# A change to a kernel

A Trainium2 kernel in raw Bass. Each change is traced through the code before it is run; then its result is given, and at the end why.

## The inputs

From the reference program:

~~~python
D_MODEL = 1024
BATCH = 1
SEQ = 256
DEPTH = 1
DEC_BATCH = 8
DEC_SEQ = 1
PAST_LEN = 2048
PAGE_SIZE = 128
N_BRANCH = 4
BR_WIDTH = D_MODEL // 2
N_GROUPS = 4
GROUP_CH = BR_WIDTH // N_GROUPS
CHUNK = 128
CONV_B_WIDTH = 3
POOL_WINDOWS = (2, 4, 8, 16)
POOL_STATE = max(POOL_WINDOWS) - 1
CONF_WIDTH = 31
N_EXPERTS = 64
TOP_K = 8
N_EXPERT_GROUPS = 8
TOPK_GROUPS = 4
D_EXPERT = D_MODEL // 4
D_SHARED = D_EXPERT
ROUTED_SCALE = 2.5
EPS = 1e-6
A_COLS = 2 * BR_WIDTH
B_COLS = 3 * BR_WIDTH
C_COLS = BR_WIDTH
D_COLS = 2 * BR_WIDTH
G_COLS = N_BRANCH * D_MODEL
IN_COLS = A_COLS + B_COLS + C_COLS + D_COLS + G_COLS
IN_SPLITS = (A_COLS, A_COLS + B_COLS, A_COLS + B_COLS + C_COLS, A_COLS + B_COLS + C_COLS + D_COLS)
kernel_name = "hybrid_gated_conv_pool_chunkmlp_moe_decoder_step"
~~~

The reference program's inputs, by name, type and shape:

~~~text
x_prompt: float32 [1, 256, 1024]
x_sample: float32 [8, 1, 1024]
state_conv: float32 [1, 8, 2, 512]
state_pool: float32 [1, 8, 15, 512]
state_conf: float32 [1, 8, 30, 512]
c_prompt: float32 [1, 1024]
c_sample: float32 [8, 1024]
ada_w: float32 [1, 1024, 6144]
ada_b: float32 [1, 6144]
norm1_g: float32 [1, 1024]
norm2_g: float32 [1, 1024]
w_in: float32 [1, 1024, 8192]
sgu_ln_g: float32 [1, 512]
sgu_ln_b: float32 [1, 512]
sgu_w: float32 [1, 4, 128, 128]
sgu_b: float32 [1, 4, 128]
conv_w: float32 [1, 3, 512]
pool_w: float32 [1, 4, 128, 128]
pool_scale: float32 [1, 512]
conf_w: float32 [1, 31, 512]
conf_b: float32 [1, 512]
conf_ln_g: float32 [1, 512]
conf_ln_b: float32 [1, 512]
w_branch: float32 [1, 4, 512, 1024]
w_out: float32 [1, 1024, 1024]
router_w: float32 [1, 1024, 64]
router_bias: float32 [1, 64]
e_gate: float32 [1, 64, 1024, 256]
e_up: float32 [1, 64, 1024, 256]
e_down: float32 [1, 64, 256, 1024]
s_gate: float32 [1, 1024, 256]
s_up: float32 [1, 1024, 256]
s_down: float32 [1, 256, 1024]
final_g: float32 [1024]
~~~

## The kernel

This version passes the check below. Parts that the changes do not touch are left out, as marked.

~~~python
from contextlib import ExitStack
import numpy as np
import concourse.bass as bass
from concourse import mybir
F32 = mybir.dt.float32
F32R = mybir.dt.float32r
I32 = mybir.dt.int32
BF16 = mybir.dt.bfloat16
ALU = mybir.AluOpType
ACT = mybir.ActivationFunctionType
AX = mybir.AxisListType
P = 128
D = 1024
KT = D // P
BR = D // 2
CT = BR // P
SEQ = 256
NS = 8
TOK = SEQ + NS
TILES = [(0, P), (P, P), (2 * P, NS)]
NC_ROWS = NS + 1
HC, HP, HF = 2, 15, 30
# ... lines 23 to 28 left out
BLK = 512
UNIT = BLK // 2
# ... lines 31 to 49 left out
MIX_ORDER = (2, 0, 1)
# ... lines 51 to 54 left out
def jobs_of_mixer():
    out = ["cT", ("ada_first", 0)] + [("hT", m) for m in range(KT // 2)] + ["hT_samples", "prow0", ("modT", 0)]
    for kind, j in BLOCKS:
# ... lines 58 to 66 left out
        elif kind == "win":
# ... lines 68 to 71 left out
            if half == 0:
                out.append(("ada", 4 + 2 * BR_ORDER.index(k)))
        elif kind == "br":
            n = BR_ORDER.index(j)
# ... lines 76 to 84 stand in the diff
JOB = {name: i for i, name in enumerate(JOBS)}
FIRST_BANK = (LIST_BANK - JOB["lists"]) % NBANK
def bank_of(name):
    return (JOB[name] + FIRST_BANK) % NBANK, JOB[name] // NBANK
# ... lines 89 to 101 left out
UNROLL = 4
# ... lines 103 to 113 left out
OVER_QUARTER = LARGE + FULL_GROUPS + 2 * LIGHT_GROUPS + 1
RANK_SCALE = float(1 << 20)
# ... lines 116 to 123 stand in the diff
SAMPLE_TILE = 32
SLOTF = 2 * KT * FE + 2 * D
LISTC = 6
TOK_HI = 256
def bass_decoder_step(nc, x_prompt, x_sample, state_conv, state_pool, state_conf, c_prompt, c_sample,
# ... lines 129 to 134 left out
    with ExitStack() as ctx:
# ... lines 136 to 143 left out
        def as_r(ap):
            return bass.AP(tensor=twins[ap.tensor.name], offset=ap.offset, ap=ap.ap)
        def sem(name):
            return ctx.enter_context(nc.semaphore(name))
        psum = ctx.enter_context(nc.psum_tensor("psum", [P, NBANK, 512], F32))
# ... lines 149 to 168 left out
        poolH = take(CT * NS * HP).rearrange("p (c s h) -> p c s h", c=CT, h=HP)
        confH = take(CT * NS * HF).rearrange("p (c s h) -> p c s h", c=CT, h=HF)
        x_sb = sb("x_sb", [P, 3, D])
        xn = sb_twin("xn", [P, 3, D])
        hT = sb_twin("hT", [P, KT, TOK])
        mod_room = sb_twin("mod_room", [P, 4 * D])
        mod = mod_room[0:NC_ROWS, :]
        bc = sb_twin("bc", [P, 4, D])
        mT = sb_twin("mT", [P, KT, TOK])
# ... lines 178 to 192 left out
        gate_col = sb("gate_col", [P, KT])
# ... lines 194 to 200 left out
        ident = sb("ident", [P, P])
# ... lines 202 to 233 left out
        zeros = sb("zeros", [P, P])
# ... lines 235 to 237 left out
        idx = sb("idx", [P, 3, 1], I32)
# ... lines 239 to 267 left out
        sums = xnf[:, 0:544].rearrange("p (a n) -> p a n", a=2)
        prod = xnf[:, 544:784].rearrange("p (s h) -> p s h", s=NS)
        stat = xnf[:, 0:2 * TOK].rearrange("p (a t) -> p a t", a=2)
        hT_hi = xnf[:, 784:784 + KT * TOK].rearrange("p (k t) -> p k t", k=KT)
        y_hi = early[:, AT_CGP:AT_CGP + CT * TOK].rearrange("p (c t) -> p c t", c=CT)
# ... lines 273 to 278 stand in the diff
        actT = hTf[:, 1024:1536].rearrange("p (b j c) -> p b j c", b=2, j=2)
        to_token = hTf[:, 1536:1536 + 2 * TOK].rearrange("p (a t) -> p a t", a=2)
        mTf = mT[:, :, :].rearrange("p k t -> p (k t)")
# ... lines 282 to 289 left out
        fing = bc[:, 1, :]
        oh = bc[:, 1, 0:6 * P].rearrange("p (b t c) -> p b t c", b=2, t=3)
        bank_full = [sem(f"bank_full{b}") for b in range(NBANK)]
        bank_free = [sem(f"bank_free{b}") for b in range(NBANK)]
# ... lines 294 to 300 stand in the diff
                   x_norm h_split v_ready ws_ready ld_param pooled_ready g2_rows dconv_ready sq_ready
                   y_split m_split sel_ready h_raw oh_ready list_done act_ready
# ... lines 303 to 306 left out
        S = {n: sem(n) for n in names}
        gathered = [sem(f"gathered{b}") for b in range(2)]
# ... lines 309 to 312 left out
        def await_full(eng, name):
            b, before = bank_of(name)
            eng.wait_ge(bank_full[b], before + 1)
            return psum[:, b, :]
        def free(ins, name):
            return ins.then_inc(bank_free[bank_of(name)[0]], 1)
        def await_freed(eng, name):
            b, before = bank_of(name)
            eng.wait_ge(bank_free[b], before + 1)
        def rows_of(i, t, n, a, b):
            return mod[0:n, i * D + a:i * D + b] if t == 2 else bc[0:n, i, a:b]
        def need(eng, sem_, value):
            if not isinstance(value, int) or value > 0:
                eng.wait_ge(sem_, value)
# ... lines 327 to 363 left out
        def rows_used(i, j):
            if isinstance(i, int) and i == 0:
                return ROWS_OF_FIRST_JOB[j]
# ... lines 367 to 376 stand in the diff
            return isinstance(i, int) and 0 < i <= LIGHT_GROUPS
        def place_of(i, j):
# ... lines 379 to 388 left out
        def buffer_of(i, s):
            return s % 2 if first_group(i) else 1 - s
        def next_sheet(i, j):
# ... lines 392 to 398 stand in the diff
                return 1 if s == 2 else 0
            if s == 1:
                return UNROLL * i
            return UNROLL * (i - 1) + (2 if isinstance(i, int) and i - 1 <= LIGHT_GROUPS else 1)
        def sums_at(i, j):
            return j == (UNROLL - 1 if first_group(i) else 1)
        def sums_before(i, j):
            if first_group(i):
                return 1 if j == UNROLL - 1 else 0
            return i + 1 if j else i
# ... lines 409 to 430 left out
        def _(sp):
            sp.dma_start(crow[0:NS], c_sample).then_inc(S["ld_c"], 16)
            sp.dma_start(crow[NS:NC_ROWS], c_prompt).then_inc(S["ld_c"], 16)
# ... lines 434 to 460 left out
            for i, u in enumerate(SPLIT):
# ... lines 462 to 471 left out
                if i >= FIRST_BRANCH:
# ... lines 473 to 477 left out
                    if 0 < n < 4 and at == 2:
                        await_full(sp, ("ada", 3 + 2 * n))
                        load_ada(4 + 2 * n)
                    if n < 4 and at == 5:
                        await_full(sp, ("ada", 4 + 2 * n))
                        load_ada(5 + 2 * n)
            await_full(sp, ("ada", 11))
# ... lines 485 to 487 left out
            for t0, p, a in ((0, P, 2), (SEQ, NS, 1)):
                sp.dma_start(y_odd[t0:t0 + p * a].rearrange("(p a) (b c) -> p (a b) c", p=p, c=P),
                             zeros[0:p, :].unsqueeze(1).to_broadcast([p, a * KT, P])).then_inc(S["tables_zero"], 16)
# ... lines 491 to 516 left out
            def reload(i, s):
# ... lines 518 to 521 left out
                pi, ps = (i if s else i - 1), (s - 1) % UNROLL
# ... lines 523 to 555 left out
            def link(ins):
                n_chain[0] += 1
                ins.then_inc(S["pool_chain"], 1)
                pool.wait_ge(S["pool_chain"], n_chain[0])
# ... lines 560 to 673 left out
        def _(pe):
            mm = nc.tensor.matmul
            def claim(name):
                b, before = bank_of(name)
                need(pe, bank_free[b], before)
                return psum[:, b, :]
            def full(ins, name):
                ins.then_inc(bank_full[bank_of(name)[0]], 1)
# ... lines 682 to 692 left out
            def turn(out, src, rows):
                return nc.tensor.transpose(out, src, ident[0:rows, 0:rows])
# ... lines 695 to 721 left out
            def ada(j):
# ... lines 723 to 857 left out
            def turn_h(t):
                t0, n = TILES[t]
                pe.wait_ge(S["h2_ready"], MIX_ORDER.index(t) + 1)
                for h in range(2):
                    out = claim(("h2T", t, h))
                    for k in range(4 * h, 4 * h + 4):
                        last = turn(out[:, (k % 4) * n:(k % 4 + 1) * n], xn[0:n, t, k:D:KT], n)
                    full(last, ("h2T", t, h))
            def mix(t, j, h, ks):
# ... lines 867 to 875 stand in the diff
                claim(("mix", t, 0))
            for ks in (range(CT), range(CT, KT)):
                for t in MIX_ORDER:
                    mix(t, 0, 0, ks)
            for t, j in MIX_JOBS:
                if j:
# ... lines 882 to 888 stand in the diff
                t0, n = TILES[t]
                for k in ks:
                    last = mm(out[0:n, t * NE:(t + 1) * NE], hT[:, k, t0:t0 + n], rtw[:, k, :], start=(k == 0), stop=(k == KT - 1))
                return last
            await_freed(pe, ("h2T", MIX_ORDER[0], 1))
            out = claim("logit_first")
# ... lines 895 to 900 stand in the diff
                await_freed(pe, ("h2T", MIX_ORDER[2], h))
                last = logits(out, MIX_ORDER[2], range(4 * h, 4 * h + 4))
            full(last, "logit")
            def shared_product(name, a, j, ks=range(KT)):
# ... lines 905 to 945 left out
            def token_list(i, j):
                e = UNROLL * i + j
                n = slots_of(i, j)
                pe.wait_ge(S["oh_ready"], e + 1)
                need(pe, S["lst_ready"], e)
                sorted_ = not (isinstance(i, int) and i == 0 and j < FIXED)
                hot, c = (oh_job, LISTC) if sorted_ else (oh, 2)
                for t in range(3):
                    rhs = (tab_job if sorted_ else tab)[:, t, :, :].rearrange("p e c -> p (e c)")
                    rhs = rhs[:, c * e:c * e + c] if isinstance(e, int) else rhs[:, bass.ds(c * e, c)]
                    last = mm(psum[0:n, LIST_BANK, 0:c], hot[:, j % 2, t, 0:n], rhs, start=(t == 0), stop=(t == 2))
                last.then_inc(S["list_done"], 1)
            def turn_rows(i, s, sums):
                g, at = sheet_of(i, s), buffer_of(i, s)
# ... lines 960 to 966 stand in the diff
            claim("lists")
            token_list(0, 0)
            shared_product("shared_gate", 0, 1, range(2))
            token_list(0, 1)
# ... lines 971 to 975 left out
            turn_rows(0, 0, 0)
            shared_product("shared_gate", 0, 1, range(4, 6))
            sort()
            shared_product("shared_gate", 0, 1, range(6, KT))
# ... lines 980 to 990 stand in the diff
                x, w = xgT[buffer_of(i, s)][:, :, at:at + rows_used(i, j)], w_gu[j]
                if ks[0] == 0:
                    pe.wait_ge(S["xgt_act"], sheet_of(i, s) + 1)
                    pe.wait_ge(S["xgt_dve"], sheet_of(i, s) + 1)
# ... lines 995 to 1001 stand in the diff
                            last = mm(psum[q * QUARTER:(q + 1) * QUARTER, j % 2, 0:P], x[:, k, :], w[:, k, 1 - q // 2, q % 2:FE:2],
                                      start=(k == 0), stop=(k == KT - 1), tile_position=(0, q * QUARTER))
                    elif rows_used(i, j) == CAP:
                        last = mm(psum[:, j % 2, :].rearrange("p (a f) -> p a f", a=2), x[:, k, :], w[:, k], start=(k == 0), stop=(k == KT - 1))
                    else:
                        mm(psum[HALF:CAP, j % 2, 0:FE], x[:, k, :], w[:, k, 0], start=(k == 0), stop=(k == KT - 1), tile_position=(0, HALF))
                        last = mm(psum[0:HALF, j % 2, 0:FE], x[:, k, :], w[:, k, 1], start=(k == 0), stop=(k == KT - 1), tile_position=(0, 0))
                if ks[-1] == KT - 1:
                    last.then_inc(S["up_done"], 1)
            def turn_act(i, j):
                e = UNROLL * i + j
                pe.wait_ge(S["act_ready"], e + 1)
                need(pe, S["actT_ready"], e)
                if rows_used(i, j) == QUARTER:
                    turn(psum[:, 2, 0:P], act[:, j % 2, 0:P], P).then_inc(S["tact_done"], 1)
                    return
                for h in range(2):
                    last = turn(psum[:, 2, h * P:(h + 1) * P], act[:, j % 2, h:FE:2], P)
                last.then_inc(S["tact_done"], 1)
            def down(i, j):
                e = UNROLL * i + j
                a, w = actT[:, j % 2], w_dn[j]
                pe.wait_ge(S["actT_ready"], e + 1)
                pe.wait_ge(down_full[j], 16 * (i + 1))
                in_last = isinstance(i, int) and i == LAST and j > 0
                if in_last:
                    pe.wait_ge(S["ys_act"], 2 * UNROLL * LAST + j)
                    pe.wait_ge(S["ys_dve"], 2 * UNROLL * LAST + j)
                else:
                    need(pe, S["ys_dve"], 2 * e - 1)
                if rows_used(i, j) == QUARTER:
                    for f in range(2):
                        for q in range(4):
                            if f == 0 and q == 2 and not in_last:
                                need(pe, S["ys_dve"], 2 * e)
                            last = mm(psum[q * QUARTER:(q + 1) * QUARTER, 3 + q // 2, 0:FE], a[:, f, 0:QUARTER], w[:, f, q * FE:(q + 1) * FE],
                                      start=(f == 0), stop=(f == 1), tile_position=(0, q * QUARTER))
                            if f and q % 2:
                                last.then_inc(S["down_done"], 1)
                elif rows_used(i, j) == CAP:
                    for h in range(2):
                        if h and not in_last:
                            need(pe, S["ys_dve"], 2 * e)
                        for f in range(2):
                            last = mm(psum[:, 3 + h, :], a[:, f, :], w[:, f, h * BLK:(h + 1) * BLK], start=(f == 0), stop=(f == 1))
                        last.then_inc(S["down_done"], 1)
                else:
                    if not in_last:
                        need(pe, S["ys_dve"], 2 * e)
                    for f in range(2):
                        left = mm(psum[HALF:CAP, 3, :], a[:, f, 0:HALF], w[:, f, 0:BLK], start=(f == 0), stop=(f == 1), tile_position=(0, HALF))
                        if f:
                            left.then_inc(S["down_done"], 1)
                        right = mm(psum[0:HALF, 4, :], a[:, f, 0:HALF], w[:, f, BLK:], start=(f == 0), stop=(f == 1), tile_position=(0, 0))
                    right.then_inc(S["down_done"], 1)
            def last_sum(a, t, h, first=False):
# ... lines 1058 to 1062 left out
            def sums(i):
# ... lines 1064 to 1069 left out
                pe.wait_ge(S["to_token_ready"], tokens)
                pe.wait_ge(S["ys_dve"], 2 * jobs)
                need(pe, S["sum_taken"], KT * i)
                pe.wait_ge(S["act_ready"], UNROLL * i + (UNROLL - 1 if first_group(i) else 1))
# ... lines 1074 to 1081 stand in the diff
                    for b, a in sheets:
                        for y in y_sheets[b]:
                            last = mm(out, as_r(y[:, c * P:(c + 1) * P]), as_r(to_token[:, a, :]),
                                      start=((b, a) == sheets[0] and y is y_sheets[b][0] and not shared_in(i)),
                                      stop=((b, a) == sheets[-1] and y is y_sheets[b][1]))
                    last.then_inc(S["sum_full"], 1)
            def turn_sums(t, h):
                pe.wait_ge(S["acc_gated"], h + 1)
# ... lines 1090 to 1092 left out
            def rows_ready(jobs):
                pe.wait_ge(S["ys_act"], 2 * UNROLL * LAST + jobs)
                pe.wait_ge(S["ys_dve"], 2 * UNROLL * LAST + jobs)
            def first_sums_of_large():
                rows_ready(1)
                pe.wait_ge(S["to_token_ready"], in_tokens(LAST, 0))
                for h in range(2):
                    turn_sums(0, h)
                    last_sum(0, 0, h)
# ... lines 1102 to 1107 stand in the diff
                       start=False, stop=False, tile_position=(0, p0))
            def last_sums():
# ... lines 1110 to 1117 stand in the diff
                    for h in range(2):
                        last_sum(1, t, h).then_inc(S["last_sum"], 1)
            def body(i, first=False, last=False):
# ... lines 1121 to 1154 stand in the diff
            body(1)
            for i in range(2, LOOP_FROM):
                body(i)
            with pe.Fori(LOOP_FROM, LAST) as i:
# ... lines 1159 to 1162 left out
            def extra(r, e, n):
# ... lines 1164 to 1171 left out
                last.then_inc(S["x_xt"], 1)
                pe.wait_ge(S["x_xgt"], n + 1)
                pe.wait_ge(S["x_w"], 48 * n + 48)
# ... lines 1175 to 1188 left out
        def _(ac):
            n_chain = [0]
            def link(ins):
                n_chain[0] += 1
                ins.then_inc(S["act_chain"], 1)
                ac.wait_ge(S["act_chain"], n_chain[0])
            def load(dst, src, name):
                ac.dma_start(dst, src).then_inc(S[name], 16)
            F = nc.scalar.activation
# ... lines 1198 to 1206 left out
            F(crow[:, :], crow[:, :], ACT.Silu).then_inc(S["c_silu"], 1)
            def row_norm(src_sem, value, done):
# ... lines 1209 to 1212 left out
                F(st[:, :, 1], st[:, :, 0], ACT.Sqrt, scale=1.0 / D, bias=epsc[:, 0:1]).then_inc(done, 1)
# ... lines 1214 to 1216 left out
            def split_until(end):
                for m in range(n_split[0], min(end, 2 * len(SPLIT))):
# ... lines 1219 to 1231 left out
                    F(as_r(high(u, q)), low(u, q), ACT.Copy).then_inc(S["w_hi"], 1)
# ... lines 1233 to 1235 left out
            def h_high(k):
                ac.wait_ge(S["h_prompt"], k + 1)
                ac.wait_ge(S["h_ready"], k + 1)
                F(as_r(hT_hi[:, k, :]), hT[:, k, :], ACT.Copy).then_inc(S["h_hi"], 1)
# ... lines 1240 to 1246 left out
            for half in range(2):
                split_until(2 * half + 1)
                ac.wait_ge(S["g1_ready"], half + 1)
                for k in range(4 * half, 4 * half + 4):
                    await_freed(ac, ("hT", k // 2))
                    F(hT[:, k, 0:SEQ], hT[:, k, 0:SEQ], ACT.Identity, scale=G1[:, k, NS:NC_ROWS], bias=S1[:, k, NS:NC_ROWS]).then_inc(S["h_prompt"], 1)
# ... lines 1253 to 1267 left out
            def state_rows(name, rows, h, prompt, sample):
# ... lines 1269 to 1272 left out
                ac.dma_start(sample[0, :, h - 1, :], rows[h:h + NS, :]).then_inc(S["st_stored"], 16)
            z_out(1, ACT.Gelu, lambda c: v_cols[:, c, :], None)
            z_out(7, ACT.Sigmoid, lambda c: tmpT[:, c, :], None)
            for c in range(CT):
                while_pe_on("win", 6, c // 2, c % 2)
                if c == 1:
                    ac.wait_ge(S["v_mean"], 1)
                    F(st[:, :, 6], st[:, :, 5], ACT.Sqrt, bias=epsc[:, 0:1]).then_inc(S["v_std"], 1)
# ... lines 1281 to 1284 left out
            ac.dma_start(chunk_v_s[0, :, 0, :], v_sb[0:NS, 2, :]).then_inc(S["v_stored"], 16)
# ... lines 1286 to 1291 left out
            def split_y(n, k):
# ... lines 1293 to 1298 left out
                elif k != 2:
                    ac.wait_ge(S["ya_ready" if k == 0 else "yd_ready"], CT)
# ... lines 1301 to 1307 stand in the diff
                else:
                    await_freed(ac, "cmean")
                    F(tmpT[:, :, :], dcv[:, :, :], ACT.Square).then_inc(S["sq_ready"], 1)
                for d in range(KT):
# ... lines 1312 to 1319 left out
                    if n == 3 and d == 3:
                        ac.wait_ge(S["dn_ready"], 1)
                        for c in range(CT):
                            F(ybr[:, 3, c, :], dcv[:, c, :], ACT.Silu, scale=col(c, R_CLNG), bias=col(c, R_CLNB)).then_inc(S["yd_ready"], 1)
# ... lines 1324 to 1330 left out
            def h2_out(t):
                t0, n = TILES[t]
                for h in range(2):
                    b = await_full(ac, ("h2T", t, h))
                    free(F(hT[:, 4 * h:4 * h + 4, t0:t0 + n], b[:, 0:4 * n].rearrange("p (k c) -> p k c", k=4), ACT.Copy), ("h2T", t, h))
            for m, t in enumerate(MIX_ORDER):
# ... lines 1337 to 1339 left out
                F(st[0:n, t, 1:2], st[0:n, t, 0:1], ACT.Sqrt, scale=1.0 / D, bias=epsc[0:n, 0:1]).then_inc(S["x2_sq"], 1)
# ... lines 1341 to 1343 left out
            def scores(name, tiles):
                b = await_full(ac, name)
                for t in tiles:
                    n = TILES[t][1]
                    last = F(sc[0:n, t, :], b[0:n, t * NE:(t + 1) * NE], ACT.Sigmoid)
                free(last, name)
# ... lines 1350 to 1355 stand in the diff
            def rows_out(i, s):
                ac.wait_ge(S["xt_done"], sheet_of(i, s) + 1)
                need(ac, S["up_done"], jobs_before_buffer(i, s))
                F(xgT[buffer_of(i, s)][:, 0:4, :], psum[:, 5, :].rearrange("p (k c) -> p k c", k=4), ACT.Copy).then_inc(S["xgt_act"], 1)
            def act_out(i, j):
# ... lines 1361 to 1365 left out
                F(actT[:, j % 2, :, 0:n], psum[:, 2, 0:at].rearrange("p (h c) -> p h c", h=2)[:, :, 0:n], ACT.Copy).then_inc(S["actT_ready"], 1)
            def gate_out(i, j):
# ... lines 1368 to 1370 left out
                ac.wait_ge(S["up_done"], e + 1)
                need(ac, S["act_ready"], e - 1)
                F(silu[0:n, j % 2, 0:width], psum[CAP - n:CAP, j % 2, 0:width], ACT.Silu).then_inc(S["silu_ready"], 1)
            def y_out(i, j):
# ... lines 1375 to 1377 left out
                if not first_group(i):
                    ac.wait_ge(S["sum_full"], KT * (i + 1))
                elif j > 1:
                    ac.wait_ge(S["sum_full"], KT)
                for h in range(2):
                    ac.wait_ge(S["down_done"], 2 * e + 1 + h)
# ... lines 1384 to 1390 left out
            def raw_out(j):
                e = UNROLL * LAST + j
                n, a, rows = rows_used(LAST, j), min(j, 1), rows_at(LAST, j)
                ac.wait_ge(S["down_done"], 2 * e + 1)
                if n == QUARTER:
                    for q in range(4):
                        if q == 2:
                            last.then_inc(S["bank3_copied"], 1)
                            ac.wait_ge(S["down_done"], 2 * e + 2)
                            ac.wait_ge(S["bank4_gated"], j + 1)
                        last = F(raw_rows[rows, a, q * FE:(q + 1) * FE], psum[q * n:(q + 1) * n, 3 + q // 2, 0:FE], ACT.Copy)
                else:
                    F(raw_rows[rows, a, 0:BLK], psum[CAP - n:CAP, 3, :], ACT.Copy).then_inc(S["bank3_copied"], 1)
                    ac.wait_ge(S["down_done"], 2 * e + 2)
                    ac.wait_ge(S["bank4_gated"], j + 1)
                    last = F(raw_rows[rows, a, BLK:D], psum[0:n, 4, :], ACT.Copy)
                last.then_inc(S["ys_act"], 1)
            def body(i, first=False, last=False):
                for j in range(UNROLL):
                    prev = not (first and j == 0)
                    pi, pj = (i if j else i - 1), (j - 1) % UNROLL
# ... lines 1412 to 1416 left out
                    if last and j:
                        raw_out(pj)
                    elif prev:
                        y_out(pi, pj)
            shared_silu(0)
# ... lines 1422 to 1427 stand in the diff
                body(i)
            with ac.Fori(LOOP_FROM, LAST) as i:
# ... lines 1430 to 1434 left out
            def extra(r, e, n):
                ac.wait_ge(S["x_gu"], n + 1)
                F(silu[:, 0, :], psum[:, 0, 0:FE], ACT.Silu).then_inc(S["x_silu"], 1)
                ac.wait_ge(S["x_tact"], n + 1)
                F(actT[:, 0], psum[:, 2, 0:2 * P].rearrange("p (h c) -> p h c", h=2), ACT.Copy).then_inc(S["x_actT"], 1)
            extra_passes(ac, longest, extra, finish=lambda: ac.wait_ge(S["x_added"], 1))
            F(sqrt_first[:], epsc[:], ACT.Sqrt)
            for m, t in enumerate(FINAL_ORDER):
# ... lines 1443 to 1445 left out
                F(st[0:n, t, 1:2], st[0:n, t, 0:1], ACT.Sqrt, scale=1.0 / D, bias=epsc[0:n, 0:1]).then_inc(S["fin_sq"], 1)
        @block.vector
        def _(ve):
# ... lines 1449 to 1454 left out
            def link(ins):
                ve.wait_ge(S["dve_chain"], mark(ins))
# ... lines 1457 to 1477 left out
            def lows_until(end):
                for m in range(n_low[0], min(end, 2 * len(SPLIT))):
                    u, q = SPLIT[m // 2], m % 2
                    ve.wait_ge(S["w_hi"], m + 1)
                    V.tensor_tensor(as_r(low(u, q)), low(u, q), as_r(high(u, q)).bitcast(F32), ALU.subtract).then_inc(S["w_lo"], 1)
# ... lines 1483 to 1485 left out
            def ada_out(j):
                b = await_full(ve, ("ada", j))
# ... lines 1488 to 1493 left out
            def first_mod_out(half):
# ... lines 1495 to 1502 left out
                b = await_full(ve, ("modT", half))[:, 0:2 * P].rearrange("p (a q r) -> p a q r", a=2, q=CT)[:, :, :, 0:NC_ROWS]
# ... lines 1504 to 1509 left out
            def h_low(k):
                ve.wait_ge(S["h_hi"], k + 1)
                V.tensor_tensor(as_r(hT[:, k, :]), hT[:, k, :], as_r(hT_hi[:, k, :]).bitcast(F32), ALU.subtract).then_inc(S["h_split"], 1)
            def h_samples(k):
# ... lines 1514 to 1516 left out
                V.tensor_tensor(hT[:, k, SEQ:TOK], hT[:, k, SEQ:TOK], S1[:, k, 0:NS], ALU.add).then_inc(S["h_ready"], 1)
# ... lines 1518 to 1559 left out
            def pooled(c):
# ... lines 1561 to 1579 left out
                V.scalar_tensor_tensor(ybr[:, 2, c, SEQ:], part, 1.0 / win, new, ALU.mult, ALU.subtract).then_inc(S["pooled_ready"], 1)
# ... lines 1581 to 1657 left out
            for c in range(CT):
                b = await_full(ve, ("pw", c))
                free(V.tensor_scalar(ybr[:, 2, c, :], b[:, 0:TOK], col(c, R_PSC), None, ALU.mult), ("pw", c))
# ... lines 1661 to 1667 stand in the diff
                    conf_taps(h)
                next_tap[0] += n
            for n, k in enumerate(BR_ORDER):
# ... lines 1671 to 1673 left out
                for d in range(KT):
# ... lines 1675 to 1677 left out
                    if d == (5 if n == 3 else 2):
                        ve.wait_ge(S["y_hi_ready"], n + 1)
                        V.tensor_tensor(as_r(ybr[:, k]), ybr[:, k], as_r(y_hi).bitcast(F32), ALU.subtract).then_inc(S["y_split"], 1)
                    if n == 3 and d == 2:
                        await_freed(ve, "cvar")
                        link(V.reciprocal(stat[:, 1, :], stat[:, 0, :]))
                        V.tensor_tensor(dcv[:, :, :], dcv[:, :, :], stat[:, 1:2, :].to_broadcast([P, CT, TOK]), ALU.mult).then_inc(S["dn_ready"], 1)
                    if d == 3:
                        if n == 0:
                            ve.wait_ge(S["ld_mod2"], 16)
                        ada_out(4 + 2 * n)
                        if n in (1, 2):
# ... lines 1690 to 1695 stand in the diff
                for d in range(KT):
                    b = await_full(ve, ("pr", k, d))
                    await_freed(ve, ("zg", k, d))
                    to = mT if n == 0 else sg
                    free(V.tensor_tensor(to[:, d, :], b[:, 0:TOK], sg[:, d, :], ALU.mult), ("pr", k, d))
                    if d == 3:
                        ada_out(5 + 2 * n)
                        if n == 2:
                            await_freed(ve, ("ada", 9))
                            V.scalar_tensor_tensor(mod[:, 2 * D:3 * D], mod[:, 2 * D:3 * D], 1.0, bc[0:NC_ROWS, 2, :], ALU.add, ALU.mult).then_inc(S["g2_rows"], 1)
                    if d % 2 == 0:
                        continue
                    if n:
                        await_freed(ve, ("pr", k, d))
                        ins = V.tensor_tensor(mT[:, d - 1:d + 1, :], mT[:, d - 1:d + 1, :], sg[:, d - 1:d + 1, :], ALU.add)
# ... lines 1711 to 1721 left out
            ve.wait_ge(S["rows_spread"], 3 * 16)
            for t, j in MIX_JOBS:
                t0, n = TILES[t]
# ... lines 1725 to 1731 stand in the diff
                    continue
                ve.wait_ge(S["x2_ready"], X2_AT[t])
                mark(V.tensor_tensor(xn[0:n, t, :], x_sb[0:n, t, :], rows_of(2, t, n, 0, D), ALU.mult))
                ve.wait_ge(S["x2_sq"], m + 1)
                link(V.reciprocal(st[0:n, t, 2:3], st[0:n, t, 1:2]))
                V.scalar_tensor_tensor(xn[0:n, t, :], xn[0:n, t, :], st[0:n, t, 2:3], rows_of(1, t, n, 0, D), ALU.mult, ALU.add).then_inc(S["h2_ready"], 1)
            def by_group(ap):
                return ap.rearrange("p t (g e) -> p t g e", g=NG)
            def route(ts):
# ... lines 1741 to 1770 left out
                V.tensor_tensor(sel[:, ts], sel[:, ts], valid[:, ts].unsqueeze(2).to_broadcast([P, n, NE]), ALU.mult).then_inc(S["sel_ready"], 1)
            await_freed(ve, "logit_first")
# ... lines 1773 to 1807 left out
            def list_out(i, j):
                e = UNROLL * i + j
                ve.wait_ge(S["list_done"], e + 1)
                n, m = slots_of(i, j), rows_used(i, j)
                b = psum[0:n, LIST_BANK, :]
                place = idx[rows_at(i, j), place_of(i, j)[0], :]
                if not first_group(i):
                    ve.wait_ge(S["token_taken"], i)
                    ve.wait_ge(S["act_ready"], e - 3)
                if first_group(i) and j < FIXED:
                    V.tensor_scalar(place, b[0:m, 0:1], BIG, None, ALU.add)
                    V.tensor_copy(gcol[0:n, j, :], b[:, 1:2]).then_inc(S["lst_ready"], 1)
                else:
                    V.tensor_scalar(place, b[0:m, 0:1], b[0:m, 1:2], BIG, ALU.add, ALU.add)
                    V.tensor_scalar(gcol[0:n, j, :], b[:, 2:3], b[:, 3:4], b[:, 4:5], ALU.add, ALU.add).then_inc(S["lst_ready"], 1)
            def rows_unused(s):
                return V.tensor_scalar(idx[HALF + QUARTER:CAP, s, :], zeros[HALF + QUARTER:CAP, 0:1], BIG, None, ALU.add)
            def take_tokens(i):
                ve.wait_ge(S["lst_ready"], UNROLL * i + UNROLL)
                if not first_group(i):
                    ve.wait_ge(S["to_token_ready"], in_tokens(i - 1, 2 if isinstance(i, int) and i == 1 else 1))
                n = 3 if first_group(i) else 2
                V.tensor_copy(token_of[:, 0:n], idx[:, 0:n, :].rearrange("p s a -> p (s a)")).then_inc(S["token_taken"], 1)
            def rows_out(i, s):
                ve.wait_ge(S["xt_done"], sheet_of(i, s) + 1)
                need(ve, S["up_done"], jobs_before_buffer(i, s))
                V.tensor_copy(xgT[buffer_of(i, s)][:, 4:8, :], psum[:, 6, :].rearrange("p (k c) -> p k c", k=4)).then_inc(S["xgt_dve"], 1)
# ... lines 1835 to 1864 left out
            def gated_out(j):
                e = UNROLL * LAST + j
                n, a, rows = rows_used(LAST, j), min(j, 1), rows_at(LAST, j)
                ve.wait_ge(S["down_done"], 2 * e + 2)
                ve.wait_ge(S["sum_full"], KT * (LAST + 1))
# ... lines 1870 to 1876 left out
                last.then_inc(S["bank4_gated"], 1)
                ve.wait_ge(S["bank3_copied"], j + 1)
# ... lines 1879 to 1884 left out
            def sheet_to_tokens(i, s, rounded=True):
                ve.wait_ge(S["token_taken"], i + 1)
                a = s % 2
                V.tensor_scalar(as_r(to_token[:, a, :]) if rounded else to_token[:, a, :], token_order, token_of[:, s:s + 1], None,
                                ALU.is_equal).then_inc(S["to_token_ready"], 1)
            def add_sums(i):
                for c in range(KT):
                    ve.wait_ge(S["sum_full"], KT * i + c + 1)
                    out = psum[:, sum_bank(c), 0:TOK]
                    if first_group(i):
                        V.tensor_copy(accT[:, c, :], out).then_inc(S["sum_taken"], 1)
                    else:
                        V.tensor_tensor(accT[:, c, :], accT[:, c, :], out, ALU.add).then_inc(S["sum_taken"], 1)
# ... lines 1898 to 1925 left out
            def body(i, first=False, last=False):
                for j in range(UNROLL):
                    prev = not (first and j == 0)
# ... lines 1929 to 1937 stand in the diff
                        for s in range(2):
# ... lines 1939 to 1943 left out
                    if not first and j == 2:
                        for s in range(2):
# ... lines 1946 to 1974 stand in the diff
                    V.tensor_tensor(accT[:, a, 0:SEQ], accT[:, a, 0:SEQ], gate_col[:, a].unsqueeze(2).to_broadcast([P, 4, SEQ]), ALU.mult).then_inc(S["acc_gated"], 1)
# ... lines 1976 to 1990 left out
            rows_out(0, 0)
            sort_out()
            shared_act(1)
# ... lines 1994 to 1999 stand in the diff
            for i in range(2, LOOP_FROM):
                body(i)
            with ve.Fori(LOOP_FROM, LAST) as i:
# ... lines 2003 to 2015 left out
            def extra(r, e, n):
# ... lines 2017 to 2023 left out
                ve.wait_ge(S["x_xt"], n + 1)
# ... lines 2025 to 2030 left out
            def add_extra():
                ve.wait_ge(S["x_fin"], 3 * 16)
                for t, (t0, n) in enumerate(TILES):
                    V.tensor_tensor(fin_extra[0:n, t], fin_extra[0:n, t], rows_of(3, t, n, 0, D), ALU.mult).then_inc(S["x_gated"], 1)
                    ve.wait_ge(S["x_gated"], t + 1)
                    last = V.tensor_tensor(x_sb[0:n, t, :], x_sb[0:n, t, :], fin_extra[0:n, t], ALU.add)
                last.then_inc(S["x_added"], 1)
                ve.wait_ge(S["x_added"], 1)
            ve.wait_ge(S["dve_chain"], n_chain[0])
            for m, t in enumerate(FINAL_ORDER):
                n = TILES[t][1]
                for h in range(2):
                    a = slice(h * BLK, (h + 1) * BLK)
                    ve.wait_ge(S["last_sum"], 2 * m + h + 1)
# ... lines 2045 to 2085 left out
~~~

## The check

Each version is built for the chip and then run in the instruction-level simulator with its race detector on. The run must end, and the outputs must be finite and agree with the reference within bounds. A version can fail by a data race, a semaphore race, a deadlock, NaN or inf, wrong values, a read of memory that it has not written, or a refusal by the build. The simulator fills memory that was never written with NaN and refuses most reads of bytes that still belong to an earlier tile.

## Change 1, to the kernel above

~~~diff
--- before.py
+++ after.py
@@ -76,9 +76,9 @@
             out += [("pr", j, d) for d in range(4)] + [("ada", 5 + 2 * n)] + [("pr", j, d) for d in range(4, KT)]
     for t, j in MIX_JOBS:
         out.append(("mix", t, j))
-        if (t, j) == (0, 1):
+        if (t, j) == (1, 0):
             out += [("h2T", 2, h) for h in range(2)]
-    out += [("h2T", 0, h) for h in range(2)] + ["logit_first"] + [("h2T", MIX_ORDER[-1], h) for h in range(2)]
+    out += [("h2T", 0, h) for h in range(2)] + ["logit_first", "gateT"] + [("h2T", MIX_ORDER[-1], h) for h in range(2)]
     out += ["logit", ("shared_gate", 0), ("shared_up", 0), ("shared_gate", 1), ("shared_up", 1), "sort_turn", "sort", "slot", "order", "lists"]
     return out
 JOBS = jobs_of_mixer()
@@ -116,8 +116,7 @@
 LAST = NE // UNROLL - 1
 LOOP_FROM = LIGHT_GROUPS + 2
 SHARED_IN = {1: (0,), 2: (1,)}
-GATE_COLUMNS_AT = (2, 0)
-GATE_COLUMNS = 3 * P
+SUM_BANKS = (5, 6, 0, 5, 6, 0, 5, 0)
 SHEETS = 2 * LAST + 3
 LAST_BANKS = ((5, 6), (0, 1))
 SAMPLE_BANK = LIST_BANK
@@ -273,6 +272,7 @@
         m_hi = sg
         v_cols = sg[:, 0:CT, :]
         squares = early[:, AT_CGP:AT_CGP + D]
+        m_samples = poolH.rearrange("p c s h -> p (c s h)")[:, 0:KT * (SAMPLE_TILE + NS)].rearrange("p (k m) -> p k m", k=KT)
         spare_hi = [early[:, AT_GLUP:AT_GLUP + KT * UNIT], early[:, AT_YBR1:AT_YBR1 + KT * UNIT]]
         silu = hTf[:, 0:512].rearrange("p (b f) -> p b f", b=2)
         act = hTf[:, 512:1024].rearrange("p (b f) -> p b f", b=2)
@@ -294,7 +294,7 @@
         ring_full = [sem(f"ring_full{s}") for s in range(RING)]
         ada_full = [sem(f"ada_full{s}") for s in range(KT)]
         names = """cnt_ready ld_c ya_ready v_stored row_out rows_spread sh_load ld_mod2 consts tables_zero x2_sq
-                   sh_down_load h2_stored up_done down_done x_xt x_w tokens_in to_token_ready bank3_copied bank4_gated sum_full sum_taken token_taken gate_turned gate_col acc_gated last_sum x_fin x_gated x_added
+                   sh_down_load h2_stored up_done down_done x_xt x_w tokens_in to_token_ready bank3_copied bank4_gated sum_full sum_taken token_taken acc_gated last_sum x_fin x_gated x_added
                    fin_ready out_done pool_chain ld_stage wg_masked states_done w_hi w_lo h2_ready
                    lst_ready xt_done dma_may_go ys_act ys_dve x2_ready
                    ld_fin x_idx x_gat x_y x_sc st_stored c_silu
@@ -367,10 +367,10 @@
             return (ROWS_OF_LIGHT_JOB if isinstance(i, int) and i <= LIGHT_GROUPS else ROWS_OF_JOB)[j]
         def shared_in(i):
             return SHARED_IN.get(i, ()) if isinstance(i, int) else ()
-        def gate_columns_at(i, j):
-            return isinstance(i, int) and (i, j) == GATE_COLUMNS_AT
         def sum_bank(c):
-            return (5, 6, 0)[c % 3]
+            return SUM_BANKS[c]
+        def sum_ahead(c):
+            return max((b + 1 for b in range(c) if SUM_BANKS[b] == SUM_BANKS[c]), default=0)
         def first_group(i):
             return isinstance(i, int) and i == 0
         def light_group(i):
@@ -392,7 +392,7 @@
             if j == UNROLL - 1:
                 return None if isinstance(i, int) and i == LAST else (i + 1, 0)
             if first_group(i):
-                return ((0, 1), (0, 2), None)[j]
+                return (0, 2) if j == 1 else None
             return (i, 1) if j == (1 if light_group(i) else 0) else None
         def jobs_before_buffer(i, s):
             if first_group(i):
@@ -867,9 +867,18 @@
                 t0, n = TILES[t]
                 w = parts("out", j, h)
                 out = psum[0:n, bank_of(("mix", t, j))[0], h * UNIT:(h + 1) * UNIT].rearrange("p (q n) -> p q n", q=2)
+                if t == 2:
+                    both = psum[0:SAMPLE_TILE + NS, bank_of(("mix", t, j))[0], h * UNIT:(h + 1) * UNIT].rearrange("p (q n) -> p q n", q=2)
+                    for k in ks:
+                        if (j, h) == (0, 0):
+                            pe.wait_ge(S["m_split"], k + 1)
+                        if k:
+                            mm(out, as_r(m_samples[:, k, 0:NS]), w[1][:, k], start=False, stop=False)
+                        last = mm(both, as_r(m_samples[:, k, :]), w[0][:, k], start=(k == 0), stop=(k == KT - 1))
+                        if not k:
+                            last = mm(out, as_r(m_samples[:, k, 0:NS]), w[1][:, k], start=False, stop=False)
+                    return last
                 for k in ks:
-                    if (t, j, h) == (2, 0, 0):
-                        pe.wait_ge(S["m_split"], k + 1)
                     last = mm3(out, [as_r(m_hi[:, k, t0:t0 + n]), as_r(mT[:, k, t0:t0 + n])], [x[:, k] for x in w], start=(k == 0), stop=(k == KT - 1))
                 return last
             for t in MIX_ORDER:
@@ -882,7 +891,7 @@
                     claim(("mix", t, j))
                     mix(t, j, 0, range(KT))
                 full(mix(t, j, 1, range(KT)), ("mix", t, j))
-                if (t, j) == (0, 1):
+                if (t, j) == (1, 0):
                     turn_h(2)
             turn_h(0)
             def logits(out, t, ks):
@@ -895,6 +904,11 @@
             logits(out, MIX_ORDER[0], range(KT))
             await_freed(pe, ("h2T", MIX_ORDER[1], 1))
             full(logits(out, MIX_ORDER[1], range(KT)), "logit_first")
+            await_freed(pe, ("ada", 11))
+            out = claim("gateT")
+            for c in range(KT):
+                last = turn(out[:, c * NC_ROWS:(c + 1) * NC_ROWS], mod[:, 3 * D + c * P:3 * D + (c + 1) * P], NC_ROWS)
+            full(last, "gateT")
             turn_h(MIX_ORDER[2])
             out = claim("logit")
             for h in range(2):
@@ -960,7 +974,7 @@
                 pe.wait_ge(gathered[at], 16 * (1 + s // 2 if first_group(i) else i + 1 + s))
                 need(pe, S["xgt_act"], g)
                 need(pe, S["xgt_dve"], g)
-                need(pe, S["sum_taken"], KT * sums)
+                need(pe, S["sum_taken"], KT * sums - 1)
                 for k in range(KT):
                     last = turn(psum[:, 5 + k // 4, (k % 4) * P:(k % 4 + 1) * P], xg[at][:, k:D:KT], P)
                 last.then_inc(S["xt_done"], 1)
@@ -980,11 +994,6 @@
             shared_product("shared_up", 1, 1)
             await_freed(pe, ("shared_up", 0))
             await_freed(pe, ("shared_gate", 1))
-            def gate_columns():
-                pe.wait_ge(S["rows_spread"], 4 * 16)
-                for c in range(KT):
-                    last = mm(psum[:, 2, GATE_COLUMNS + c:GATE_COLUMNS + c + 1], bc[:, 3, c * P:(c + 1) * P], ident[:, 0:1], start=True, stop=True)
-                last.then_inc(S["gate_turned"], 1)
             def up(i, j, ks):
                 e = UNROLL * i + j
                 s, at = place_of(i, j)
@@ -995,7 +1004,7 @@
                     pe.wait_ge(gu_full[j], 32 * (i + 1))
                     need(pe, S["act_ready"], e - 1)
                     if j == 2 and not first_group(i) or first_group(i - 1) and j == 0:
-                        pe.wait_ge(S["sum_taken"], KT * sums_before(i, j) - 2)
+                        pe.wait_ge(S["sum_taken"], KT * sums_before(i, j))
                 for k in ks:
                     if rows_used(i, j) == QUARTER:
                         for q in range(4):
@@ -1074,8 +1083,8 @@
                 if shared_in(i):
                     pe.wait_ge(S["sh_down_load"], 16)
                 for c in range(KT):
-                    if c > 2:
-                        pe.wait_ge(S["sum_taken"], KT * i + c - 2)
+                    if sum_ahead(c):
+                        pe.wait_ge(S["sum_taken"], KT * i + sum_ahead(c))
                     out = psum[:, sum_bank(c), 0:TOK]
                     for f in shared_in(i):
                         mm(out, sh_dn[:, f, c * P:(c + 1) * P], sh_actT[:, f, :], start=(f == shared_in(i)[0]), stop=False)
@@ -1102,6 +1111,7 @@
                 pe.wait_ge(S["lst_ready"], NE)
                 for h in range(2):
                     last_sum(0, 2, h, first=True)
+            def turn_samples():
                 for c in range(KT):
                     p0 = SAMPLE_TILE * (c // 4)
                     mm(psum[p0:p0 + NS, SAMPLE_BANK, (c % 4) * P:(c % 4 + 1) * P], accT[:, c, SEQ:TOK], ident[:, :],
@@ -1110,8 +1120,9 @@
                 turn_act(LAST, UNROLL - 1)
                 pe.wait_ge(S["act_ready"], NE)
                 turn_sums(1, 1)
+                down(LAST, UNROLL - 1)
                 last_sum(0, 1, 1)
-                down(LAST, UNROLL - 1)
+                turn_samples()
                 rows_ready(UNROLL)
                 pe.wait_ge(S["to_token_ready"], in_tokens(LAST, 1))
                 for t in FINAL_ORDER:
@@ -1121,34 +1132,32 @@
                 for j in range(UNROLL):
                     prev = not (first and j == 0)
                     pi, pj = (i if j else i - 1), (j - 1) % UNROLL
-                    up(i, j, range(4))
-                    if prev:
-                        if gate_columns_at(pi, pj):
-                            pe.wait_ge(S["gate_col"], 1)
-                        turn_act(pi, pj)
-                    else:
+                    if not prev:
+                        up(i, j, range(2))
                         for name in (("shared_up", 1), "sort_turn", "sort"):
                             await_freed(pe, name)
                         token_list(0, 2)
-                    up(i, j, range(4, KT))
-                    if not prev:
+                        up(i, j, range(2, 4))
+                        turn_rows(0, 1, 0)
+                        up(i, j, range(4, 6))
                         token_list(0, 3)
+                        up(i, j, range(6, KT))
+                    else:
+                        up(i, j, range(4))
+                        turn_act(pi, pj)
+                        up(i, j, range(4, KT))
+                    if not last:
+                        token_list(i + 1, j)
                     if sums_at(i, j):
                         sums(i)
                     if next_sheet(i, j):
                         turn_rows(*next_sheet(i, j), sums_before(i, j))
-                    if not last and j == UNROLL - 1:
-                        token_list(i + 1, j)
                     if last and j == UNROLL - 1:
                         pe.wait_ge(S["act_ready"], NE - 1)
                         turn_sums(1, 0)
                         last_sum(0, 1, 0)
                     if prev:
                         down(pi, pj)
-                    if not last and j < UNROLL - 1:
-                        token_list(i + 1, j)
-                    if gate_columns_at(i, j):
-                        gate_columns()
                     if last and j == 2:
                         first_sums_of_large()
             body(0, first=True)
@@ -1301,7 +1310,8 @@
                 F(as_r(y_hi), ybr[:, k], ACT.Copy).then_inc(S["y_hi_ready"], 1)
             def merged_high(q):
                 ac.wait_ge(S["mrg_ready"], q + 1)
-                F(as_r(m_hi[:, 2 * q:2 * q + 2, :]), mT[:, 2 * q:2 * q + 2, :], ACT.Copy).then_inc(S["m_hi_ready"], 1)
+                F(as_r(m_samples[:, 2 * q:2 * q + 2, 0:NS]), mT[:, 2 * q:2 * q + 2, SEQ:TOK], ACT.Copy)
+                F(as_r(m_hi[:, 2 * q:2 * q + 2, 0:SEQ]), mT[:, 2 * q:2 * q + 2, 0:SEQ], ACT.Copy).then_inc(S["m_hi_ready"], 1)
             for n, k in enumerate(BR_ORDER):
                 if n < 3:
                     split_y(n, k)
@@ -1350,6 +1360,8 @@
             scores("logit_first", MIX_ORDER[:2])
             h2_out(MIX_ORDER[2])
             scores("logit", MIX_ORDER[2:])
+            b = await_full(ac, "gateT")
+            free(F(gate_col[:], b[:, 0:KT * NC_ROWS].rearrange("p (c r) -> p c r", r=NC_ROWS)[:, :, NS], ACT.Copy), "gateT")
             def shared_silu(j):
                 b = await_full(ac, ("shared_gate", j))
                 free(F(sh_silu[:, j, :], b[:, 0:TOK], ACT.Silu), ("shared_gate", j))
@@ -1422,6 +1434,7 @@
             rows_out(0, 0)
             shared_silu(1)
             await_full(ac, ("shared_up", 1))
+            rows_out(0, 1)
             body(0, first=True)
             body(1)
             for i in range(2, LOOP_FROM):
@@ -1661,7 +1674,8 @@
             def merged_low(q):
                 d = 2 * q
                 ve.wait_ge(S["m_hi_ready"], q + 1)
-                V.tensor_tensor(as_r(mT[:, d:d + 2, :]), mT[:, d:d + 2, :], as_r(m_hi[:, d:d + 2, :]).bitcast(F32), ALU.subtract).then_inc(S["m_split"], 2)
+                V.tensor_tensor(as_r(m_samples[:, d:d + 2, SAMPLE_TILE:]), mT[:, d:d + 2, SEQ:TOK], as_r(m_samples[:, d:d + 2, 0:NS]).bitcast(F32), ALU.subtract)
+                V.tensor_tensor(as_r(mT[:, d:d + 2, 0:SEQ]), mT[:, d:d + 2, 0:SEQ], as_r(m_hi[:, d:d + 2, 0:SEQ]).bitcast(F32), ALU.subtract).then_inc(S["m_split"], 2)
             next_tap = [0]
             def more_taps(n):
                 for h in range(next_tap[0], next_tap[0] + n):
@@ -1690,6 +1704,8 @@
                             more_taps(1)
                 if n in (1, 2):
                     more_taps(1)
+                if n == 1:
+                    V.tensor_copy(as_r(m_samples[:, :, NS:SAMPLE_TILE]), zeros[:, 0:SAMPLE_TILE - NS].unsqueeze(1).to_broadcast([P, KT, SAMPLE_TILE - NS]))
                 if n == 2:
                     ve.wait_ge(S["dve_chain"], n_chain[0])
                     ve.sem_inc(S["dconv_ready"], 1)
@@ -1725,7 +1741,12 @@
                 m = MIX_ORDER.index(t)
                 b = await_full(ve, ("mix", t, j))
                 a = slice(j * BLK, (j + 1) * BLK)
-                free(V.tensor_tensor(xn[0:n, t, a], b[0:n, :], rows_of(0, t, n, a.start, a.stop), ALU.mult), ("mix", t, j))
+                if t == 2:
+                    link(V.tensor_copy(xn[0:n, t, a], b[SAMPLE_TILE:SAMPLE_TILE + n, :]))
+                    link(V.tensor_tensor(xn[0:n, t, a], b[0:n, :], xn[0:n, t, a], ALU.add))
+                    free(V.tensor_tensor(xn[0:n, t, a], xn[0:n, t, a], rows_of(0, t, n, a.start, a.stop), ALU.mult), ("mix", t, j))
+                else:
+                    free(V.tensor_tensor(xn[0:n, t, a], b[0:n, :], rows_of(0, t, n, a.start, a.stop), ALU.mult), ("mix", t, j))
                 await_freed(ve, ("mix", t, j))
                 V.tensor_tensor(x_sb[0:n, t, a], x_sb[0:n, t, a], xn[0:n, t, a], ALU.add).then_inc(S["x2_ready"], 1)
                 if j == 0:
@@ -1929,9 +1950,15 @@
                     pi, pj = (i if j else i - 1), (j - 1) % UNROLL
                     if j == 0:
                         take_tokens(i)
+                    if first and j == 0:
+                        ve.wait_ge(S["token_taken"], 1)
+                        rows_unused(0)
+                        link(rows_unused(1))
                     if not last:
                         one_hot(i + 1, j)
                     gated(i, j)
+                    if not last:
+                        list_out(i + 1, j)
                     if first and j == 1:
                         ve.wait_ge(S["tokens_in"], 1)
                         link(V.tensor_copy(token_order, token_order.bitcast(I32)))
@@ -1946,29 +1973,16 @@
                             sheet_to_tokens(i, s, rounded=not last)
                     if next_sheet(i, j):
                         rows_out(*next_sheet(i, j))
-                    if first and j == 0:
-                        ve.wait_ge(S["token_taken"], 1)
-                        rows_unused(0)
-                        link(rows_unused(1))
-                    if not last and j == UNROLL - 1:
-                        list_out(i + 1, j)
                     if last and j:
                         gated_out(pj)
                     elif prev:
                         y_out(pi, pj)
-                    if not last and j < UNROLL - 1:
-                        list_out(i + 1, j)
-                    if gate_columns_at(i, j):
-                        gate_columns()
                     if last and j == 1:
                         gate_sums()
                     if first and j == UNROLL - 1:
                         rows_beyond()
-            def gate_columns():
-                ve.wait_ge(S["gate_turned"], 1)
-                V.tensor_copy(gate_col[:], psum[:, 2, GATE_COLUMNS:GATE_COLUMNS + KT]).then_inc(S["gate_col"], 1)
             def gate_sums():
-                ve.wait_ge(S["gate_col"], 1)
+                await_freed(ve, "gateT")
                 ve.wait_ge(S["sum_taken"], KT * (LAST + 1))
                 for h in range(2):
                     a = slice(4 * h, 4 * h + 4)
@@ -1994,6 +2008,7 @@
             one_hot(0, 2)
             one_hot(0, 3)
             list_out(0, 2)
+            rows_out(0, 1)
             list_out(0, 3)
             body(0, first=True)
             body(1)
~~~

### Trace

1. The diff in order.
 - Jobs: `h2T 2` moves behind mix (1,0); a `gateT` job is inserted after `logit_first`.
 - Constants: `SUM_BANKS` replaces the c % 3 rule; the gate-column constants and two semaphores go.
 - `m_samples` is a [P, 8, 40] view of `poolH`.
 - `next_sheet` for group 0 loses (0,1).
 - PE: tile 2 of `mix` uses `m_samples`; eight gate transposes; `turn_rows` waits for 8*sums - 1; `up` waits for the full 8*sums; `sums` waits by `sum_ahead`; `turn_samples` is split off and comes after the last `down`; in `body`, `token_list(i+1, j)` now precedes `sums` and `turn_rows`.
 - ACT: sample highs, `gate_col` copy, early `rows_out(0, 1)`.
 - DVE: sample lows, zero padding, sample mix evacuation in three ops, `rows_unused` earlier, `list_out(i+1, j)` directly behind `gated`, early `rows_out(0, 1)`.

2. Job banks. `lists` stays in LIST_BANK, since FIRST_BANK is derived from it. Counting back from bank 7: order 6, slot 5, sort 4, sort_turn 3, shared_up1 2, shared_gate1 1, shared_up0 0, shared_gate0 7, logit 6, h2T(1,·) 5 and 4, gateT 3. `sort_turn` claims bank 3 after ACT frees `gateT`. ACT does so behind `scores("logit")`, whose matmuls PE issues before `sort_turn`. No cycle arises.

3. `gateT` content. Each transpose takes nine rows of `mod[:, 3*D + c*P ...]` into nine columns; column NS is the prompt row, and 8*9 = 72 columns fit. PE waits for `("ada", 11)` to be freed. `gate_sums` waits with `await_freed(ve, "gateT")`, which the ACT copy increments. This closes, apart from the left-out body of `ada_out`.

4. Does `h2T 2` behind (1,0) wait for a later mix? It needs both halves of tile 2. MIX_JOBS is left out; the old place behind (0,1) fits a tile-major order, where (1,0) comes later still. PE and JOBS move alike. Nothing printed shows a fault.

5. Sum banks: (5,6,0,5,6,0,5,0). `sum_ahead` gives 0,0,0,1,2,3,4,6. For c=7 the last tenant of bank 0 is c=5, so six taken is right. Banks 5 and 6 are free after seven are taken, matching `KT * sums - 1`; with sums = 0 the value is -1 and `need` skips it. Bank 0 is reused by `up(i, 2)` and `up(1, 0)`, which wait for all eight. Closed.

6. `m_samples`: 8*40 = 320 of `poolH`'s 480 floats. Columns 0:8 hold highs, 8:32 zeros, 32:40 lows. `both` with start at k=0 covers rows 0 to 39, so per the Trainium skill's PSUM page it clears the bits of quadrants 0 and 1 in the bank. The 8-row product of high samples with low weights then adds. Half h=1 starts after half 0 is complete, so clearing bits loses nothing. DVE adds rows 32:40 and 0:8 through linked ops, with at most one PSUM input each. The sum is the same three products. Whether `take` room has a twin, and who last reads `poolH`, stands in left-out lines.

7. Early sheet (0,1). PE: `up(0,0)` part, `token_list(0,2)` (lists 0 and 1 are out), `turn_rows(0,1,0)` waiting for `gathered[1]` at 16 and both xgt counts at 1. ACT and DVE each have `rows_out(0,1)` before `body`, DVE after `list_out(0,2)`. `token_list(0,3)` needs `lst_ready` 3, already given. `next_sheet(0,0)` is None, so nobody copies twice. Closed. It also puts the gather for sheet 1 before `rows_unused(1)`, which writes `idx` sheet 1.

8. Moved lists, for deadlock. At step j DVE does `one_hot`, `gated(i, j)`, `list_out(i+1, j)`. PE has issued `up(i, j)` and `token_list(i+1, j)` before `sums`, so `list_done` arrives. `act_ready >= e - 3` = 4i+j+1 is met by the `gated` just before. No cycle.

9. Moved lists, for the memory they write. `list_out(i+1, j)` writes `idx[rows_at, place_of(i+1, j)[0], :]`. Its other user is the gather for sheets of group i, and the question is whether that gather has read `idx` by then. Which jobs sit on which sheet follows from the printed counts. `jobs_before_buffer` for s=0 gives `UNROLL * (i - 1) + (2 if ... i - 1 <= LIGHT_GROUPS else 1)`: in a light group jobs 0 and 1 use sheet 0, in a later group only job 0 does. `next_sheet` agrees: sheet 1 is turned at j=1 in a light group and j=0 otherwise.
 - Light to light, j=1: job 1 writes sheet 0, whose gather `up(i, 0)` already consumed. Closed.
 - Ordinary to ordinary, j=1: job 1 writes sheet 1, turned at j=0. Closed.
 - Group 0 to 1: j=0 and 1 write sheet 0; j=2 writes sheet 1, turned long before. Closed.
 - i = LIGHT_GROUPS, j=1: group i+1 is ordinary, so `list_out(i+1, 1)` writes `idx` sheet 1, while sheet 1 of group i is only turned in this very step.

10. That last case, followed through. Before: PE did `turn_rows(i, 1)`, which waits for `gathered`, then `down`, then `token_list(i+1, 1)`; DVE did `rows_out(i, 1)` (wait `xt_done`) before `list_out(i+1, 1)`. Two chains put the gather first. After: PE does `token_list(i+1, 1)` before `turn_rows(*next_sheet(i, j))`, and DVE does `list_out(i+1, 1)` before `rows_out(*next_sheet(i, j))`. The waits left for the write are `list_done`, `token_taken >= i+1` and `act_ready`. `token_taken` covers only DVE's own read into `token_of`. `up(i, 1)` uses sheet 0 and proves only that sheet's gather. None of these follows completion of the gather of sheet (i, 1), which reads `idx[:, 1]`. The Pool lines are left out and unchanged; an unseen chain could order it, but none is printed. In time the gather probably lands earlier, so values may be right while the order is missing.

11. Remaining places. `gcol[:, j]` is covered by `act_ready`. `turn_samples` accumulates in SAMPLE_BANK after `last_sum(0, 2, h, first=True)`, and the last `down` writes banks 3 and 4 only. `down(LAST, 3)` waits for rows of job 2, which ACT and DVE produce without `last_sum(0,1,1)`. Closed.

12. Weighing. Banks, counts and arithmetic close. The one open fault is the write of `idx` sheet 1 by `list_out(LIGHT_GROUPS + 1, 1)` against the gather of sheet (LIGHT_GROUPS, 1), which lost both orderings. The forecast is a data race, with doubt because the gather's own lines are left out.

Verdict before the run: it fails with a data race (chance of passing: 40 in 100).

### Result

The version failed with a data race.

~~~text
RaceCondition: Single-core race (core 0)
WRITE(idx) without proper synchronization with prior op READ(idx) that updates gathered0 to 64, but this WRITE only waited on gathered0 >= 48.
Prior Instruction I-746 :  PL DMACopy out=[dt.float32@xn_set:[[3072, 128], [1, 1024]]] in=[dt.float32@h_table_set:[[1024, 264], [1, 1024]], dt.uint32@idx_set+1:[[3, 128], [1, 1]], R[Pool_last_token]] queue=qPoolDynamic mode=Copy oob_is_err=False cce_op=AluOpType.bypass single_packet=False ant_dge_precooked=False  update:S[gathered0]+=16
Current Instruction I-8119 : DVE TensorScalarPtr wait:S[act_ready]>=10 out=[dt.int32@idx_set+193:[[3, 32], [1, 1]]] in=[dt.float32@psum_set+3584:[[4096, 32], [1, 1]], dt.float32@psum_set+3585:[[4096, 32], [1, 1]], 4096] op0=AluOpType.add reverse0=False op1=AluOpType.add reverse1=False apply_transpose=False is_tensor_scalar_addr=False is_scalar_tensor_tensor=False is_tensor_tensor_scan=False negate_second_output=False 
~~~

## Trying a fix

Steps 9 and 10 found this. `act_ready` >= 10 gives e = 13, which is `list_out(3, 1)`; `idx_set+193` is partition 64 of sheet 1; `gathered0` to 64 is the gather of sheet (2, 1). So `LIGHT_GROUPS` is 2, and only that step needs its list behind `turn_rows` and `rows_out` again.

~~~diff
--- before.py
+++ after.py
@@ -395,4 +395,6 @@
                 return (0, 2) if j == 1 else None
             return (i, 1) if j == (1 if light_group(i) else 0) else None
+        def list_behind_sheet(i, j):
+            return isinstance(i, int) and (i, j) == (LIGHT_GROUPS, 1)
         def jobs_before_buffer(i, s):
             if first_group(i):
@@ -1147,5 +1149,5 @@
                         turn_act(pi, pj)
                         up(i, j, range(4, KT))
-                    if not last:
+                    if not last and not list_behind_sheet(i, j):
                         token_list(i + 1, j)
                     if sums_at(i, j):
@@ -1153,4 +1155,6 @@
                     if next_sheet(i, j):
                         turn_rows(*next_sheet(i, j), sums_before(i, j))
+                    if list_behind_sheet(i, j):
+                        token_list(i + 1, j)
                     if last and j == UNROLL - 1:
                         pe.wait_ge(S["act_ready"], NE - 1)
@@ -1958,5 +1962,5 @@
                         one_hot(i + 1, j)
                     gated(i, j)
-                    if not last:
+                    if not last and not list_behind_sheet(i, j):
                         list_out(i + 1, j)
                     if first and j == 1:
@@ -1974,4 +1978,6 @@
                     if next_sheet(i, j):
                         rows_out(*next_sheet(i, j))
+                    if list_behind_sheet(i, j):
+                        list_out(i + 1, j)
                     if last and j:
                         gated_out(pj)
~~~

At (2, 1) the tensor engine waits for `gathered` before the list, and the vector engine waits for `xt_done` before writing `idx`. Both move together, so `sums` still gets its `sum_taken` and `down` still precedes the vector engine's `y_out` wait. Counts of `list_done` and `lst_ready` keep their order. The other group borders close by the sheet table. The remaining risk is a later fault in the loop or the last group, which the first message may have hidden. Chance of passing: 82 in 100.

The patched version passed the check.

The run confirms that putting the list of step (2, 1) behind the sheet's turn removes the race, and no later fault shows; the patched version was not run on a chip. The patch cures the fault with more order than needed: the `xt_done` wait in the vector engine's `rows_out` already orders the write. The tensor engine's moved `token_list` gives up its early place there. Its half alone would deadlock by the printed code: `list_out` would wait for a list behind `sums`, and `sums` waits for a `sum_taken` that the vector engine gives only behind `list_out`. No run tested either half alone.

## Why change 1 failed

The deciding rule comes from the message: a gather must have finished reading its index buffer before that buffer is overwritten. The DMA page of the Trainium skill makes the full completion count the sign that a DMA is done. Before the change, PE's wait on `gathered` and DVE's wait on `xt_done` passed that count on to the write. The overview page calls unsynchronised access a real hazard, so a chip could gather wrong rows; not run there.

The trace in hindsight. The trace's forecast was right, by the real cause. Steps 9 and 10 decided it, and both hold. Step 9 inferred job placement from counts because `place_of` is left out; the message's sheet offset +1 bears it out. Step 10 left the Pool lines open; the message settles that no unseen chain orders this pair beyond 48. Its remark that the gather "probably lands earlier" is a guess that no run tested. Steps 3, 4 and 6 rested partly on left-out lines: `ada_out`, the MIX_JOBS order, and the twin and last reader of `poolH`. The patched version keeps all that code and passes, so in the simulator those doubts close.

To carry over. When a write to a reused index buffer is moved ahead of the step that waited for the gather reading it, check every kind of group change, above all where the job-to-sheet map switches. Name the remaining wait that covers that gather's full completion count, directly or through a chain of waits on other engines.
